# A change to a kernel

A Trainium2 kernel in Tile. Each change is traced through the code before it is run; then its result is given, and at the end why.

## The inputs

From the reference program:

~~~python
D_MODEL = 1024
BATCH = 1
SEQ = 1024
DEPTH = 1
DEC_BATCH = 8
DEC_SEQ = 1
PAST_LEN = 2048
PAGE_SIZE = 128
HEAD_DIM = 64
HEADS_PER_GROUP = 4
ATTN_GROUPS = ((128, 1), (512, 4), (2048, 16))
N_ATTN_GROUPS = len(ATTN_GROUPS)
ATTN_WIDTH = N_ATTN_GROUPS * HEADS_PER_GROUP * HEAD_DIM
ATTN_OUT_WIDTH = HEADS_PER_GROUP * HEAD_DIM
SSM_CH_PER_GROUP = 16
SSM_STATE = 64
SSM_WIDTH = D_MODEL // 2
SSM_GROUPS = SSM_WIDTH // SSM_CH_PER_GROUP
D_FF = 2816
DT_MIN = 0.01
DT_MAX = 0.1
RMS_EPS = 1e-6
Q_BLOCK = 128
COL_Q = SSM_WIDTH
COL_K = COL_Q + ATTN_WIDTH
COL_V = COL_K + ATTN_WIDTH
COL_GATE_SSM = COL_V + ATTN_WIDTH
COL_GATE_ATTN = COL_GATE_SSM + D_MODEL
IN_WIDTH = COL_GATE_ATTN + D_MODEL
kernel_name = "gated_s5_dilated_attn_macaron_step"
~~~

The reference program's inputs, by name, type and shape:

~~~text
x_prompt: float32 [1, 1024, 1024]
x_sample: float32 [8, 1, 1024]
cache_kv_w128: float32 [1, 8, 128, 2, 4, 64]
cache_kv_w512: float32 [1, 8, 512, 2, 4, 64]
cache_kv_w2048: float32 [1, 8, 2048, 2, 4, 64]
state_ssm_re: float32 [1, 8, 32, 64]
state_ssm_im: float32 [1, 8, 32, 64]
g_ffn1: float32 [1, 1024]
w1_gate: float32 [1, 1024, 2816]
w1_up: float32 [1, 1024, 2816]
w1_down: float32 [1, 2816, 1024]
g_mix: float32 [1, 1024]
w_in: float32 [1, 1024, 4864]
g_q: float32 [1, 3, 64]
g_k: float32 [1, 3, 64]
ssm_a_re: float32 [1, 32, 64]
ssm_a_im: float32 [1, 32, 64]
ssm_log_dt: float32 [1, 32]
ssm_b_re: float32 [1, 32, 64, 16]
ssm_b_im: float32 [1, 32, 64, 16]
ssm_c_re: float32 [1, 32, 16, 64]
ssm_c_im: float32 [1, 32, 16, 64]
ssm_d: float32 [1, 512]
w_glu: float32 [1, 512, 512]
b_glu: float32 [1, 512]
w_ssm_proj: float32 [1, 512, 1024]
w_attn_proj: float32 [1, 256, 1024]
w_o: float32 [1, 1024, 1024]
g_ffn2: float32 [1, 1024]
w2_gate: float32 [1, 1024, 2816]
w2_up: float32 [1, 1024, 2816]
w2_down: float32 [1, 2816, 1024]
~~~

## The kernel

This version passes the check below. Parts that the changes do not touch are left out, as marked.

~~~python
import math
from contextlib import ExitStack
import numpy as np
import concourse.bass as bass
import concourse.tile as tile
from concourse import mybir
F32 = mybir.dt.float32
F32R = mybir.dt.float32r
I32 = mybir.dt.int32
AF = mybir.ActivationFunctionType
ALU = mybir.AluOpType
PSUM = bass.MemoryType.PSUM
D = 1024
KT = 8
NT = 1032
CH = 344
# ... lines 17 to 22 stand in the diff
LN2 = math.log(2.0)
RC = (0.9999999722595986, -0.5000001942512718, 0.3752462980896746, -0.31223542387747644)
WIN = (128, 512, 2048)
DIL = (1, 4, 16)
GB = (1, 1, 1, 1, 1, 1, 1, 0)
# ... lines 28 to 32 left out
XB = 5
# ... lines 34 to 41 left out
INS = ['x_prompt', 'x_sample', 'cache_kv_w128', 'cache_kv_w512', 'cache_kv_w2048', 'state_ssm_re', 'state_ssm_im',
       'g_ffn1', 'w1_gate', 'w1_up', 'w1_down', 'g_mix', 'w_in', 'g_q', 'g_k', 'ssm_a_re', 'ssm_a_im', 'ssm_log_dt',
       'ssm_b_re', 'ssm_b_im', 'ssm_c_re', 'ssm_c_im', 'ssm_d', 'w_glu', 'b_glu', 'w_ssm_proj', 'w_attn_proj', 'w_o',
       'g_ffn2', 'w2_gate', 'w2_up', 'w2_down']
# ... lines 46 to 50 left out
class Step:
# ... lines 52 to 54 left out
    def consts(s):
# ... lines 56 to 58 left out
        s.ident = s.cst.tile([128, 128], F32, name="ident")
        nc.vector.tensor_scalar(s.ident, ip, 0.0, None, op0=ALU.is_equal)
        s.ones = s.cst.tile([128, 128], F32, name="ones")
# ... lines 62 to 70 left out
        s.gains = s.cst.tile([128, 3, KT], F32, name="gains")
        for z, nm in enumerate(('g_ffn1', 'g_mix', 'g_ffn2')):
            nc.gpsimd.dma_start(s.gains[:, z], s.i[nm].rearrange("o (k p) -> p (o k)", p=128))
        s.gqk = s.cst.tile([128, 2, 3], F32, name="gqk")
        for z, nm in enumerate(('g_q', 'g_k')):
# ... lines 76 to 80 left out
    def rsq(s, pool, p, scale, n=CH):
        nc = s.nc
        v, r0, t, e = (pool.tile([128, CH], F32, name=f"rs{z}", bufs=1)[:, :n] if n == CH else
                       pool.tile([128, n], F32, name=f"rn{z}", bufs=2) for z in range(4))
        nc.scalar.activation(v, p, AF.Identity, scale=scale, bias=s.eps)
        nc.scalar.activation(r0, v.bitcast(I32), AF.Exp, scale=-0.5 * LN2 / 8388608.0, bias=s.seed)
        nc.scalar.activation(t, r0, AF.Square)
        nc.vector.tensor_mul(v, v, t)
        nc.vector.tensor_scalar(e, v, 1.0, None, op0=ALU.subtract)
        nc.vector.tensor_scalar(t, e, RC[3], RC[2], op0=ALU.mult, op1=ALU.add)
        nc.vector.tensor_mul(t, t, e)
        nc.vector.scalar_tensor_tensor(t, t, RC[1], e, op0=ALU.add, op1=ALU.mult)
        nc.vector.scalar_tensor_tensor(e, t, RC[0], r0, op0=ALU.add, op1=ALU.mult)
        return e
    def norm(s, pool, c, z, xT, ah, al):
        nc = s.nc
        ss = pool.tile([128, CH], F32, name="ss", bufs=1)
        for k in range(KT):
            if k == 0:
                nc.scalar.activation(ss, xT[c][:, k], AF.Square)
            else:
                sq = pool.tile([128, CH], F32, name="sq", bufs=2)
                nc.scalar.activation(sq, xT[c][:, k], AF.Square)
                (nc.gpsimd if k <= PN[z] else nc.vector).tensor_add(ss, ss, sq)
        p = s.pt.tile([128, 512], F32, name="pT")
        nc.tensor.matmul(p[:, :CH], s.ones, ss, start=True, stop=True)
        s.scaled(pool, c, z, xT, ah, al, s.rsq(pool, p[:, :CH], 1.0 / D))
# ... lines 108 to 114 left out
    def loadw(s, src, k=KT, d=0):
        nc = s.nc
        raw = s.wp.tile([128, KT, 128], F32, name="raw", bufs=2)
        dst = raw[:, :k]
        nc.sync.dma_start(dst.rearrange("p (d k) q -> p d (k q)", d=d) if d else dst, src)
        s.shift()
        h = s.wp.tile([128, KT, 128], F32R, name="wh", bufs=4)
        l = s.wp.tile([128, KT, 128], F32R, name="wl", bufs=4)
        with s.tc.high_priority(offset=WP):
            nc.scalar.copy(h[:, :k], raw[:, :k])
            nc.vector.tensor_sub(l[:, :k], raw[:, :k], h[:, :k])
        return h, l
    def colw(s, w, c0, k=KT):
        return s.loadw(w[0].rearrange("(k p) f -> p k f", p=128)[:, :, c0:c0 + 128], k)
    def mm3(s, p, W, A, kts, first=True, last=True):
# ... lines 130 to 137 left out
    def dense(s, W, c, kts=None, A=None):
        p = s.pm.tile([128, 512], F32, name="pm")
        s.mm3(p[:, :CH], W, A or (s.ah[c], s.al[c]), kts or [(k, k) for k in range(KT)])
        return p[:, :CH]
    def new_act(s):
        s.ah = [s.act.tile([128, KT, CH], F32R, name=f"ah{c}") for c in range(NCH)]
        s.al = [s.act.tile([128, KT, CH], F32R, name=f"al{c}") for c in range(NCH)]
    def ffn(s, hp, tmp, wg, wu, wd, xT, after, fill=None, lg=4):
        nc = s.nc
        H = {}
        def gateup(f):
            Wg, Wu = s.pre or (s.colw(wg, 128 * f), s.colw(wu, 128 * f))
            s.pre = None
            hh = hp.tile([128, NCH, CH], F32R, name="hh")
            hl = hp.tile([128, NCH, CH], F32R, name="hl")
            for c in range(NCH):
                pg, pu = s.dense(Wg, c), s.dense(Wu, c)
                h = tmp.tile([128, CH], F32, name="h")
                nc.scalar.activation(h, pg, AF.Silu)
                nc.vector.tensor_mul(h, h, pu)
                nc.scalar.copy(hh[:, c], h)
                nc.vector.tensor_sub(hl[:, c], h, hh[:, c])
            H[f] = hh, hl
        def down(fs):
            W = [s.loadw(wd[0][128 * f:128 * f + 128, :].rearrange("p (m q) -> p m q", q=128)) for f in fs]
            last = fs[-1] == NF - 1
            if last:
                order = [(m, c) for c in range(NCH) for m in range(KT)]
            else:
                order = [(m, c) for m in range(KT) for c in range(NCH)]
            for m, c in order:
                p = s.pm.tile([128, 512], F32, name="pm")[:, :CH]
                for i, f in enumerate(fs):
                    s.mm3(p, W[i], H[f], [(m, c)], i == 0, i == len(fs) - 1)
                nc.vector.scalar_tensor_tensor(xT[c][:, m], p, 0.5, xT[c][:, m], op0=ALU.mult, op1=ALU.add)
                if last:
                    after(c, m)
        for f in range(0, NF, 2):
            gateup(f)
            gateup(f + 1)
            if f and f < NF - 2:
                down((f - 2, f - 1))
            if fill:
                fill(f // 2)
        if lg < 4:
            down(range(NF - 4, NF - lg))
        down(range(NF - lg, NF))
    def pexp(s, out, x, t):
        V = s.nc.vector
# ... lines 187 to 189 left out
        V.tensor_scalar(k, k, MAGIC, None, op0=ALU.subtract)
# ... lines 191 to 195 left out
        V.tensor_scalar(ki, k, 127.0, 8388608.0, op0=ALU.add, op1=ALU.mult)
        V.scalar_tensor_tensor(out, p, 1.0, ki.bitcast(F32), op0=ALU.add, op1=ALU.mult)
    def ssm_pools(s, pp, tp):
        def t(sh, dt=F32, pool=None):
# ... lines 200 to 209 left out
        V = nc.vector
        t, _ = s.ssm_pools(tp, tp)
# ... lines 212 to 216 left out
        pa = s.pt.tile([128, 512], F32, name="pT")
        for h in range(2):
            nc.tensor.transpose(pa[:, 32 * h:32 * h + 32], a2[:, h], s.ident[:32, :32])
        are, aim = t([128, 32]), t([128, 32])
# ... lines 221 to 230 left out
        V.tensor_scalar(k, k, MAGIC, None, op0=ALU.subtract)
        c1, c2 = 6.28125, float(np.float32(1.9350051879882812e-3))
# ... lines 233 to 235 left out
        sn, cs = t([128, 32]), t([128, 32])
# ... lines 237 to 294 left out
        V = nc.vector
# ... lines 296 to 311 left out
            pc = s.pt.tile([128, 512], F32, name="pT")
# ... lines 313 to 330 left out
            pc = s.pt.tile([128, 512], F32, name="pT")
# ... lines 332 to 347 left out
    def ssm_tables(s, tp, tmp, n):
        nc = s.nc
        V, P = nc.vector, nc.gpsimd
# ... lines 351 to 360 left out
            return tmp.tile([128, CH], F32, name=nm, bufs=2 if nm in ("sq", "xn") else 1)[:, :sh]
        for g0 in (4 * n - 4, 4 * n - 2):
# ... lines 363 to 368 left out
            L = 1
# ... lines 370 to 401 left out
            pb = s.pt.tile([128, 2, 2, 128], F32, name="pT")
# ... lines 403 to 422 left out
        V, P = nc.vector, nc.gpsimd
        g0 = 4 * bt
        sl = slice(g0, g0 + 4)
        def T(nm, sh, bufs=2):
# ... lines 427 to 435 left out
        U = T("U", [128, 4, 144])
# ... lines 437 to 441 left out
        w, VT, w2 = T("w", [128, 4, 128], 1), T("VT", [128, 4, 128], 1), T("w2", [128, 4, 128], 1)
# ... lines 443 to 445 left out
            pv = s.pt.tile([128, 2, 144], F32, name="pT")
# ... lines 447 to 461 left out
        S = T("S", [128, 4, 137])
# ... lines 463 to 468 left out
        Y = T("Y", [128, 4, 136])
        for h in range(2):
            py = s.pt.tile([128, 2, 136], F32, name="pT")
# ... lines 472 to 499 left out
        p = s.pt.tile([128, 512], F32, name="pT")
# ... lines 501 to 505 left out
        p = s.pt.tile([128, 512], F32, name="pT")
# ... lines 507 to 515 left out
        V = nc.vector
        ip, ev = tp.tile([128, 256], I32, name="aip"), tp.tile([128, 128], I32, name="aev")
# ... lines 518 to 521 left out
        V.tensor_scalar(s.m12, f, 0.0, NEG, op0=ALU.is_lt, op1=ALU.mult)
        V.tensor_scalar(f, f, 128.0, NEG, op0=ALU.is_gt, op1=ALU.mult)
# ... lines 524 to 526 left out
        V.tensor_scalar(s.m3, s.m3, NEG, None, op0=ALU.mult)
# ... lines 528 to 535 left out
        two = (b > 0) if g == 0 else (b % 2 == 1) if g == 1 else False
# ... lines 537 to 543 left out
            p = s.pt.tile([128, 4, 128], F32, name="pT")
# ... lines 545 to 565 left out
            p = s.pt.tile([128, 4, 128], F32, name="pT")
# ... lines 567 to 577 left out
        p = s.pt.tile([128, 512], F32, name="pT")
# ... lines 579 to 586 left out
    def unit(s, ap, hp, g, qT, kT, vx):
        nc = s.nc
        V = nc.vector
        st_, nm = ap.tile([128, 2, 2, 8], F32, name="st"), ap.tile([128, 2, 8], F32, name="nm")
        mx, dn = st_[:, 0], st_[:, 1]
        num = ap.tile([128, 8, 128], F32, name="num", bufs=NUM)
        for b in range(8):
# ... lines 594 to 606 left out
            pt = s.pt.tile([128, 2, 2, 128], F32, name="pT")
# ... lines 608 to 612 left out
            acc = s.pacc.tile([128, 128], F32, name="acc")
            for h in range(2):
                hs = slice(64 * h, 64 * h + 64)
# ... lines 616 to 618 left out
        pm = s.pt.tile([128, 512], F32, name="pT")
# ... lines 620 to 624 left out
    def combine(s, ap, hp, nums):
        nc = s.nc
        V = nc.vector
# ... lines 628 to 630 left out
        for z in range(2):
            for g in range(3):
# ... lines 633 to 635 left out
                else:
                    r, n = 4 * g, 32 // g
                    for h in range(2):
                        src = s.m_d[hp, g, z, h]
                        if g == 1:
                            src = src.rearrange("(r f) n -> r (f n)", f=2)
# ... lines 642 to 649 left out
        w = ap.tile([16, 3, 128], F32, name="cw", bufs=1)
# ... lines 651 to 667 left out
        for hf in range(2):
            acc = s.ao[:, hp, 512 * hf:512 * hf + 512]
# ... lines 670 to 677 left out
    def sample_att(s, ap, hp):
        nc = s.nc
        V = nc.vector
        f0 = 128 * hp
# ... lines 682 to 703 left out
        ev = big()
        nc.sync.dma_start(ev[:3], s.s_d[2].rearrange("b (g f) -> g b f", g=3)[:, :, f0:f0 + 128])
        ps = s.pt.tile([128, 512], F32, name="pT")
# ... lines 707 to 714 left out
        V.tensor_reduce(dn, P, op=ALU.add, axis=mybir.AxisListType.X)
        V.reciprocal(dn, dn)
        V.tensor_scalar(P, P, dn, None, op0=ALU.mult)
        pt = s.pt.tile([128, 4, 16], F32, name="pT")
# ... lines 719 to 725 left out
        for hf in range(2):
            px = s.pt.tile([128, 4, 128], F32, name="pT")
            for b in range(4 * hf, 4 * hf + 4):
                for g in range(3):
                    nc.tensor.matmul(px[:2, b % 4], PT[:, g, 2 * b:2 * b + 2], vs[g][:, b], start=g == 0, stop=False)
                nc.tensor.matmul(px[:2, b % 4], PT[:3, 3, 2 * b:2 * b + 2], ev[:3, b], start=False, stop=True)
            nc.scalar.copy(o2[:, 4 * hf:4 * hf + 4], px[:2])
        po = s.pt.tile([128, 8, 2], F32, name="pT")
        for b in range(8):
            nc.tensor.transpose(po[:, b], o2[:, b], s.ident[:2, :2])
        for h in range(2):
            nc.vector.tensor_copy(s.ao[64 * h:64 * h + 64, hp, 1024:1032], po[64 * h:64 * h + 64, :, h])
    def run(s):
        tc, nc, i = s.tc, s.nc, s.i
        with ExitStack() as ctx:
            def pool(c, name, bufs=1, **kw):
                return c.enter_context(tc.tile_pool(name=name, bufs=bufs, reuse_waits="tile", **kw))
            s.u_d = tc.dram_tile([32, 8, 16, 128], F32, name="u_d")
            s.us_d = tc.dram_tile([512, 8], F32, name="us_d")
            s.y_d = tc.dram_tile([512, NT], F32, name="y_d")
            s.yg_d = tc.dram_tile([512, NT], F32, name="yg_d")
            s.g_d = tc.dram_tile([16, 128, NCH, CH], F32, name="g_d")
            s.m_d = tc.dram_tile([2, 3, 2, 2, 8, 128], F32, name="m_d")
            s.w_d = tc.dram_tile([2, 2, 8, 3, 128], F32, name="w_d")
            s.p_d = tc.dram_tile([128, 32], F32, name="p_d")
            s.ha_d = tc.dram_tile([128, 2, 8, 32], F32, name="ha_d")
            s.b_d = tc.dram_tile([128, 32, 128], F32, name="b_d")
            s.c_d = tc.dram_tile([128, 32, 144], F32, name="c_d")
            s.t_d = tc.dram_tile([32, 16, 240], F32, name="t_d")
# ... lines 755 to 762 stand in the diff
                if n:
                    s.pn = pool(c, "pn", n, space=PSUM)
                    s.pacc = pool(c, "pacc", acc, space=PSUM)
                    s.ps = pool(c, "ps", sc, space=PSUM)
            s.consts()
            copies = []
            for g in (2, 1, 0):
                for b in range(8):
                    n = WIN[g] - 1
                    for r0 in range(0, n, 256):
                        r1 = min(n, r0 + 256)
                        copies.append((s.o[7 + g][0, b, r0:r1].rearrange("r x h d -> r (x h d)"),
                                       i['cache_kv_w%d' % WIN[g]][0, b, r0 + 1:r1 + 1].rearrange("r x h d -> r (x h d)")))
            s.loads = 0
            def shift():
                s.loads += 1
# ... lines 779 to 784 stand in the diff
                xT = [xp.tile([128, KT, CH], F32, name=f"xT{c}") for c in range(NCH)]
                s.new_act()
                def first():
                    s.pre = s.colw(i['w1_gate'], 0), s.colw(i['w1_up'], 0)
                with ExitStack() as c_:
                    s.load_x(pool(c_, "xrp"), xT, first)
                stp = pool(c1, "stp")
                hp = pool(c1, "hp", 4)
                def after(c, m):
                    if m < KT - 1:
                        return
                    if c == 0:
                        s.new_act()
# ... lines 798 to 812 stand in the diff
        for b in range(9):
            n = 128 if b < 8 else 8
            xr = tmp.tile([128, D], F32, name="xr", bufs=XB)
            nc.sync.dma_start(xr[:n], s.i['x_prompt'][0, 128 * b:128 * b + 128, :] if b < 8 else s.i['x_sample'][:, 0, :])
            if b == 2:
                first()
            ss, sq = tmp.tile([128, 1], F32, name="xs", bufs=2), tmp.tile([128, D], F32, name="xq", bufs=1)
            if n < 128:
                nc.vector.memset(ss, 1.0)
            nc.scalar.activation(sq[:n], xr[:n], AF.Square, accum_out=ss[:n])
            r = s.rsq(tmp, ss, 1.0 / D, 1)
            dg = tmp.tile([128, 128], F32, name="dg", bufs=2)
            nc.vector.tensor_scalar(dg, s.ident, r, None, op0=ALU.mult)
            c0 = 128 * b
            pieces = []
            while c0 < 128 * b + n:
                c = c0 // CH
                c1 = min((c + 1) * CH, 128 * b + n)
                pieces.append((c, slice(c0 - c * CH, c1 - c * CH), slice(c0 - 128 * b, c1 - 128 * b)))
                c0 = c1
            for c, cs, bs in pieces:
                if c not in R:
                    R[c] = s.pm.tile([128, 512], F32, name="pm")
                nc.tensor.matmul(R[c][:, cs], s.ones, dg[:, bs], start=True, stop=True)
            for hf in range(2):
                p = s.pt.tile([128, 4, 128], F32, name="pT")
                for k in range(4):
                    nc.tensor.transpose(p[:, k, :n], xr[:n, (hf * 4 + k) * 128:(hf * 4 + k + 1) * 128], s.ident[:n, :n])
                for c, cs, bs in pieces:
# ... lines 842 to 864 stand in the diff
        for c in range(NCH):
            p = s.dense(W, c)
            g = gp.tile([128, CH], F32, name="gt", bufs=2)
            nc.scalar.activation(g, p, AF.Tanh, scale=0.5)
            nc.sync.dma_start(s.g_d[m][:, c], g)
    def qk_tile(s, ap, tmp, z, hp, g):
        nc = s.nc
        W = s.colw(s.i['w_in'], 512 + 768 * z + 256 * g + 128 * hp)
        t = ap.tile([128, NT], F32, name="qT" if z == 0 else "kT")
        for c in range(NCH):
            p = s.dense(W, c)
            tc_ = t[:, CH * c:CH * c + CH]
            nc.scalar.copy(tc_, p)
            sq = tmp.tile([128, CH], F32, name="rs0", bufs=1)
            nc.scalar.activation(sq, tc_, AF.Square)
            p2 = s.pn.tile([128, 512], F32, name="pT" if s.pn is s.pt else "pn")
            nc.tensor.matmul(p2[:, :CH], s.bones, sq, start=True, stop=True)
            r = s.rsq(tmp, p2[:, :CH], 1.0 / 64)
            nc.vector.scalar_tensor_tensor(tc_, tc_, s.gqk[:, z, g:g + 1], r, op0=ALU.mult, op1=ALU.mult)
        return t
    def v_tile(s, ap, hp, g):
        W = s.colw(s.i['w_in'], 512 + 1536 + 256 * g + 128 * hp)
        t = ap.tile([128, NT], F32, name="vT", bufs=1)
# ... lines 888 to 894 stand in the diff
        def gates(n):
            for _ in range(n):
                s.gate(gp, s.ngate)
                s.ngate += 1
        def head(hp, g):
# ... lines 900 to 910 stand in the diff
                        psum(c, 3, 5)
                        s.pn = s.pt
                        with ExitStack() as c_:
                            s.att_setup(pool(c_, "atmp"))
                        up, kp = pool(c, "up"), pool(c, "kp")
                        s.ssm_setup(kp)
                        sp = pool(c, "sp", 2)
                        for m in range(4):
                            s.u_tile(up, m)
                        for bt in range(8):
                            s.ssm_batch(sp, bt)
                            gates(GB[bt])
                        s.ssm_finish(sp)
                        hd = head(0, 0)
                    with ExitStack() as c:
                        psum(c, 3, 5)
                        s.glu(pool(c, "glup"))
                        gates(GG)
                    ap = pool(cp, "ap", 2)
                    with ExitStack() as c:
                        psum(c, 3, 1, 1, 1, 1)
                        order = [(hp, g) for hp in range(2) for g in range(3)]
                        for n, (hp, g) in enumerate(order):
# ... lines 934 to 938 left out
                            nums.append(s.unit(ap, hp, g, qT, kT, vx))
                            if n < 5:
                                hd = head(*order[n + 1])
# ... lines 942 to 945 left out
                with ExitStack() as c:
                    psum(c, 5, 3)
                    yp = pool(c, "yp", side="right")
                    s.combine(ap, 1, nums)
# ... lines 950 to 976 stand in the diff
        ut, us = up.tile([128, 8, 128], F32, name="ut"), up.tile([128, 8], F32, name="us", bufs=2)
        for ch in range(NCH):
            p = s.dense(W, ch)
            nn = 43 if ch < 2 else 42
            nc.scalar.copy(ut[:, :, 43 * ch:43 * ch + nn].rearrange("p j n -> p n j"),
                           p[:, :8 * nn].rearrange("p (n j) -> p n j", j=8))
            if ch == 2:
                nc.scalar.copy(us, p[:, 336:344])
# ... lines 985 to 989 left out
    def ssm_proj(s, ap, tmp, yp):
        nc = s.nc
        gh, gl = yp.tile([128, 4, NT], F32R, name="gh"), yp.tile([128, 4, NT], F32R, name="gl")
        ys = ap.tile([128, 4, 8], F32, name="ys", bufs=1)
        nc.sync.dma_start(ys, s.yg_d.rearrange("(m p) n -> p m n", p=128)[:, :, 1024:1032])
        for m in range(4):
            parts = [(ys[:, m], gh[:, m, 1024:1032], gl[:, m, 1024:1032])]
            for hf in range(2):
                y = ap.tile([128, 4, 128], F32, name="P", bufs=2)
                nc.sync.dma_start(y, s.yg_d[128 * m:128 * m + 128, 512 * hf:512 * hf + 512].rearrange("p (j n) -> p j n", j=4))
                parts.append([y.rearrange("p j n -> p n j")] + [
                    t[:, m, 0:1024].rearrange("p (n j) -> p n j", j=8)[:, :, 4 * hf:4 * hf + 4] for t in (gh, gl)])
            for a, h, l in parts:
                nc.scalar.mul(h, a, 0.5)
                nc.vector.scalar_tensor_tensor(l, a, 0.5, h.bitcast(F32), op0=ALU.mult, op1=ALU.subtract)
        s.part = [s.act.tile([128, KT, CH], F32, name=f"ah{c}") for c in range(NCH)]
        for m in range(KT):
            W = s.colw(s.i['w_ssm_proj'], 128 * m, 4)
            for ch in range(NCH):
                cs = slice(CH * ch, CH * ch + CH)
                g = tmp.tile([128, CH], F32, name=f"rs{(3 * m + ch) % 4}", bufs=1)
                nc.sync.dma_start(g, s.g_d[m][:, ch])
                p = s.dense(W, ch, [(k, k) for k in range(4)], (gh[:, :, cs], gl[:, :, cs]))
                nc.vector.scalar_tensor_tensor(s.part[ch][:, m], g, 1.0, p, op0=ALU.add, op1=ALU.mult)
    def attn_proj(s, tmp, oh, ol, ch):
        nc = s.nc
        cs = slice(CH * ch, CH * ch + CH)
# ... lines 1017 to 1023 stand in the diff
            nc.vector.scalar_tensor_tensor(g, g, 1.0, p, op0=ALU.add, op1=ALU.mult)
# ... lines 1025 to 1040 stand in the diff
def kernel(**inputs):
    import concourse.bacc as _bacc
    from concourse.bass_utils import run_bass_kernel_spmd as _run
    nc = _bacc.Bacc("TRN2", target_bir_lowering=False, num_devices=1)
    arrays, args = {}, []
    for name in INS:
        a = np.ascontiguousarray(inputs[name])
        arrays[f"in_{name}_dram"] = a
        args.append(nc.dram_tensor(f"in_{name}_dram", a.shape, mybir.dt.from_np(a.dtype), kind="ExternalInput").ap())
    for i, shape in enumerate(OUTS):
        args.append(nc.dram_tensor(f"out_{i}_dram", shape, F32, kind="ExternalOutput").ap())
# ... lines 1052 to 1055 left out
~~~

## The check

Each version is built for the chip and then run in the instruction-level simulator with its race detector on. The run must end, and the outputs must be finite and agree with the reference within bounds. A version can fail by a data race, a semaphore race, a deadlock, NaN or inf, wrong values, a read of memory that it has not written, or a refusal by the build. The simulator fills memory that was never written with NaN and refuses most reads of bytes that still belong to an earlier tile. Tile gives a tile its slot at its first write; tiles of one tag take their slots in the order in which the code first writes them, while other ready work may be reordered; a deadlock over slots is found when the kernel is built.

## Change 1, to the kernel above

~~~diff
--- before.py
+++ after.py
@@ -17,6 +17,7 @@
 NCH = 3
 DFF = 2816
 NF = DFF // 128
+NP = NF // 2
 EPS = 1e-6
 NEG = -1e30
 MAGIC = 12582912.0
@@ -755,8 +756,8 @@
             s.r_d = tc.dram_tile([128, 32, 2, 128], F32, name="r_d")
             s.s_d = tc.dram_tile([3, 8, 768], F32, name="s_d")
             s.x_d = tc.dram_tile([NCH, 128, KT, CH], F32, name="x_d")
+            s.hs_d = tc.dram_tile([9, NP, 128, 2, CH], F32, name="hs_d")
             s.cst = pool(ctx, "cst")
-            s.wp = pool(ctx, "wp")
             s.act = pool(ctx, "act")
             def psum(c, a, b, n=0, acc=0, sc=0):
                 s.pm, s.pt = pool(c, "pm", a, space=PSUM), pool(c, "pt", b, space=PSUM)
@@ -779,6 +780,8 @@
                 if copies and s.loads > SH:
                     tc.keep_in_program_order(nc.scalar.dma_start(*copies.pop(0)))
             s.shift = shift
+            s.cw = ExitStack()
+            s.wp = pool(s.cw, "wp")
             with ExitStack() as c1:
                 psum(c1, 6, 2)
                 xp, tmp = pool(c1, "xp"), pool(c1, "tmp", 2)
@@ -798,15 +801,24 @@
                     s.norm(tmp, c, 1, xT, s.ah, s.al)
                     nc.sync.dma_start(s.x_d[c], xT[c])
                 s.ffn(hp, tmp, i['w1_gate'], i['w1_up'], i['w1_down'], xT, after, lambda n: s.ssm_tables(stp, tmp, n), LG)
-            with ExitStack() as c4:
-                xT, tmp = s.mix(psum, c4)
-                psum(c4, 6, 2)
-                hpc = ExitStack()
-                hp = pool(hpc, "hp2", 4)
-                s.ffn(hp, tmp, i['w2_gate'], i['w2_up'], i['w2_down'], xT, lambda c, m: s.store_x(tmp, xT, c, m))
-                while copies:
-                    shift()
-                hpc.close()
+            s.mix(psum)
+            s.wq, s.nq = pool(ctx, "wq"), 0
+            psum(ctx, 6, 2)
+            with ExitStack() as c6:
+                hp = pool(c6, "hp2")
+                c2, c01 = ExitStack(), ExitStack()
+                x2, tmp, x01 = pool(c2, "x2"), pool(c2, "tmp2", 2), pool(c01, "x01")
+                xT = [(x2 if c == 2 else x01).tile([128, KT, CH], F32, name=f"xT{c}") for c in range(NCH)]
+                s.join(pool, tmp, xT)
+                s.ep = pool(ctx, "ep", side="right")
+                s.wprep(i['w2_gate'], i['w2_up'])
+                s.out_norm(tmp, xT)
+                c01.close()
+                s.ep2 = pool(ctx, "ep2", side="right")
+                s.ffn_up(pool, c6, c2, hp)
+            s.ffn_down(pool(ctx, "wd", side="right"), pool(ctx, "yo"), i['w2_down'])
+            while copies:
+                shift()
     def load_x(s, tmp, xT, first):
         nc = s.nc
         R = {}
@@ -842,23 +854,6 @@
                     (nc.vector.tensor_copy if hf else nc.scalar.copy)(xT[c][:, 4 * hf:4 * hf + 4, cs], p[:, :, bs])
             if b in (2, 5, 8):
                 s.scaled(tmp, b // 3, 0, xT, s.ah, s.al, R[b // 3][:, :CH])
-    def store_x(s, tmp, xT, c, m):
-        nc = s.nc
-        if m % 4 < 3:
-            return
-        f0 = 128 * (m - 3)
-        for t0 in range(0, CH, 128):
-            n = min(128, CH - t0)
-            xr = tmp.tile([128, 4, 128], F32, name="xr", bufs=6)
-            p = s.pt.tile([128, 4, 128], F32, name="pT")
-            for k in range(4):
-                nc.tensor.transpose(p[:n, k], xT[c][:, m - 3 + k, t0:t0 + n], s.ident)
-            (nc.vector.tensor_copy if t0 == 128 else nc.scalar.copy)(xr[:n], p[:n])
-            g0 = c * CH + t0
-            k = min(n, 1024 - g0)
-            nc.sync.dma_start(s.o[0][0][g0:g0 + k, f0:f0 + 512], xr[:k].rearrange("p a b -> p (a b)"))
-            if k < n:
-                nc.sync.dma_start(s.o[1][:, 0, f0:f0 + 512], xr[k:n].rearrange("p a b -> p (a b)"))
     def gate(s, gp, m):
         nc = s.nc
         W = s.colw(s.i['w_in'], 2816 + 128 * m)
@@ -888,7 +883,7 @@
         for c in range(NCH):
             s.nc.scalar.copy(t[:, CH * c:CH * c + CH], s.dense(W, c))
         return t
-    def mix(s, psum, ctx):
+    def mix(s, psum):
         tc, nc, i = s.tc, s.nc, s.i
         def pool(c, name, bufs=1, **kw):
             return c.enter_context(tc.tile_pool(name=name, bufs=bufs, reuse_waits="tile", **kw))
@@ -900,11 +895,12 @@
             qT, kT, vT = s.qk_tile(qp, tmp, 0, hp, g), s.qk_tile(qp, tmp, 1, hp, g), s.v_tile(qp, hp, g)
             return qT, kT, vT, s.make_v(qp, hp, g, vT)
         s.ngate = 0
-        with ExitStack() as c2:
-            aop = pool(c2, "aop", side="right")
+        with s.cw:
+            s.cao = ExitStack()
+            aop = pool(s.cao, "aop", side="right")
             s.ao = aop.tile([128, 2, NT], F32, name="ao")
-            gp, tmp = pool(c2, "gp", side="right"), pool(c2, "tmpq", 2, side="right")
             with ExitStack() as cp:
+                gp, tmp = pool(cp, "gp", side="right"), pool(cp, "tmpq", 2, side="right")
                 with ExitStack() as c0:
                     qp = pool(c0, "qp", 2, side="right")
                     with ExitStack() as c:
@@ -950,27 +946,55 @@
                     gates(16 - s.ngate)
                     s.sample_att(ap, 1)
                     s.ssm_proj(ap, tmp, yp)
-            xp, tmp2 = pool(ctx, "xp2"), pool(ctx, "tmp2", 2)
-            xT = [xp.tile([128, KT, CH], F32, name=f"xT{c}") for c in range(NCH)]
-            with ExitStack() as c:
-                psum(c, 6, 2)
-                yp = pool(c, "yp", side="right")
-                oh, ol = yp.tile([128, 2, NT], F32R, name="oh"), yp.tile([128, 2, NT], F32R, name="ol")
-                for hp in range(2):
-                    nc.scalar.copy(oh[:, hp], s.ao[:, hp])
-                    nc.vector.tensor_sub(ol[:, hp], s.ao[:, hp], oh[:, hp])
-                for c in range(NCH):
-                    nc.sync.dma_start(xT[c], s.x_d[c])
-                s.ah, s.al = [None] * NCH, [None] * NCH
-                s.attn_proj(tmp, oh, ol, 0)
-                s.attn_proj(tmp, oh, ol, 1)
-                s.wo(tmp2, xT, 0)
-                s.attn_proj(tmp, oh, ol, 2)
-                s.wo_norm(tmp2, xT, 0)
-                for c in (1, 2):
-                    s.wo(tmp2, xT, c)
-                    s.wo_norm(tmp2, xT, c)
-        return xT, tmp2
+    def join(s, pool, tmp, xT):
+        nc = s.nc
+        for c in range(NCH):
+            nc.sync.dma_start(xT[c], s.x_d[c])
+        s.ah, s.al = [None] * NCH, [None] * NCH
+        wa = [s.i['w_attn_proj'][0].rearrange("(k p) f -> p k f", p=128)[:, :, 512 * z:512 * z + 512] for z in range(2)]
+        wo = [s.i['w_o'][0].rearrange("(k p) f -> p k f", p=128)[:, :, 128 * m:128 * m + 128] for m in range(KT)]
+        s.wj = s.stream([(w, 2) for w in wa] * 2 + [(w, 0) for w in wo] + [(w, 2) for w in wa] + [(w, 0) for w in wo] * 2)
+        with s.cao as c:
+            yp = pool(c, "yp", side="right")
+            oh, ol = yp.tile([128, 2, NT], F32R, name="oh"), yp.tile([128, 2, NT], F32R, name="ol")
+            for hp in range(2):
+                nc.scalar.copy(oh[:, hp], s.ao[:, hp])
+                nc.vector.tensor_sub(ol[:, hp], s.ao[:, hp], oh[:, hp])
+            s.attn_proj(tmp, oh, ol, 0)
+            s.attn_proj(tmp, oh, ol, 1)
+            s.wo(xT, 0)
+            s.attn_proj(tmp, oh, ol, 2)
+    def stream(s, srcs):
+        nc = s.nc
+        q = []
+        def get(src, d):
+            n = s.nq
+            s.nq += 1
+            raw = s.wq.tile([128, KT, 128], F32, name=f"r{n % 5}")
+            nc.sync.dma_start(raw.rearrange("p (d k) q -> p d (k q)", d=d) if d else raw, src)
+            s.shift()
+            h, l = (s.wq.tile([128, KT, 128], F32R, name=f"w{(2 * n + z) % 10}") for z in range(2))
+            s.parts(raw, h, l)
+            return h, l
+        for a in srcs[:2]:
+            q.append(get(*a))
+        for n in range(len(srcs)):
+            if n + 2 < len(srcs):
+                q.append(get(*srcs[n + 2]))
+            yield q.pop(0)
+    def out_norm(s, tmp, xT):
+        side = []
+        def step(n):
+            for _ in range(n):
+                while side and next(side[0], 0) == 0:
+                    side.pop(0)
+        side.append(s.wo_norm(tmp, xT, 0))
+        s.wo(xT, 1, step)
+        side.append(s.prep[0])
+        side.append(s.wo_norm(tmp, xT, 1))
+        s.wo(xT, 2, step)
+        step(99)
+        s.norm2 = s.wo_norm(tmp, xT, 2)
     def u_tile(s, up, m):
         nc = s.nc
         W = s.colw(s.i['w_in'], 128 * m)
@@ -1017,7 +1041,7 @@
         s.ah[ch], s.al[ch] = (s.act.tile([128, KT, CH], F32R, name=nm) for nm in (("al0", "al1"), ("al2", "ah0"), ("ah1", "al0"))[ch])
         for m in range(KT):
             if m % 4 == 0:
-                W = s.loadw(s.i['w_attn_proj'][0].rearrange("(k p) f -> p k f", p=128)[:, :, 128 * m:128 * m + 512], 8, 2)
+                W = next(s.wj)
             g = tmp.tile([128, CH], F32, name=f"rs{m % 4}", bufs=1)
             nc.sync.dma_start(g, s.g_d[8 + m][:, ch])
             p = s.dense(W, ch, [(4 * k + m % 4, k) for k in range(2)], (oh[:, :, cs], ol[:, :, cs]))
@@ -1025,16 +1049,450 @@
             (nc.gpsimd if m % PA == 1 else nc.vector).tensor_add(g, g, s.part[ch][:, m])
             nc.scalar.copy(s.ah[ch][:, m], g)
             (nc.gpsimd if m % PS == 1 else nc.vector).tensor_sub(s.al[ch][:, m], g, s.ah[ch][:, m])
-    def wo(s, tmp, xT, c):
+    def wo(s, xT, c, step=None):
         nc = s.nc
         A = s.ah[c], s.al[c]
         for m in range(KT):
-            W = s.colw(s.i['w_o'], 128 * m)
-            p = s.dense(W, c, A=A)
+            p = s.dense(next(s.wj), c, A=A)
             nc.vector.scalar_tensor_tensor(xT[c][:, m], p, 0.5, xT[c][:, m], op0=ALU.mult, op1=ALU.add)
+            if step:
+                step(2)
+    SLOT = {'B11': 'al1', 'B21': 'ah2', 'B22': 'al2', 'T1': 'ah0', 'T2': 'e0', 'T3': 'e1', 'T4': 'al0', 'D0': 'ah1', 'D1': 'e2'}
+    def slot(s, name, sh, dt):
+        return (s.ep2 if name == 'e2' else s.ep if name[0] == 'e' else s.act).tile(sh, dt, name=name)
+    def parts(s, x, hi, lo):
+        s.nc.scalar.copy(hi, x)
+        s.nc.vector.tensor_sub(lo, x, hi)
     def wo_norm(s, tmp, xT, c):
-        s.ah[c], s.al[c] = (s.act.tile([128, KT, CH], F32R, name=nm) for nm in (("al1", "ah2"), ("al2", "ah0"), ("ah1", "al0"))[c])
-        s.norm(tmp, c, 2, xT, s.ah, s.al)
+        nc = s.nc
+        V = nc.vector
+        nc.gpsimd.dma_start(s.x_d[c], xT[c])
+        ss = tmp.tile([128, CH], F32, name="ss", bufs=1)
+        for k in range(KT):
+            if k == 0:
+                nc.scalar.activation(ss, xT[c][:, k], AF.Square)
+            else:
+                sq = tmp.tile([128, CH], F32, name="sq", bufs=2)
+                nc.scalar.activation(sq, xT[c][:, k], AF.Square)
+                (V if k % 2 else nc.gpsimd).tensor_add(ss, ss, sq)
+            if k % 4 == 3:
+                yield 1
+        p = s.pt.tile([128, 512], F32, name="pT")
+        nc.tensor.matmul(p[:, :CH], s.ones, ss, start=True, stop=True)
+        r = s.rsq(tmp, p[:, :CH], 1.0 / D)
+        yield 1
+        for k in range(KT):
+            V.scalar_tensor_tensor(xT[c][:, k], xT[c][:, k], s.gains[:, 2, k:k + 1], r, op0=ALU.mult, op1=ALU.mult)
+            if k % 4 == 3:
+                yield 1
+        lo, hi = xT[c][:, 0:4], xT[c][:, 4:8]
+        def put(name, x):
+            s.ops[name] = t = s.slot(s.SLOT[name], [128, 2, 4, CH], F32R)
+            s.parts(x, t[:, 0], t[:, 1])
+        if c == 0:
+            s.ops, s.xn0 = {}, (lo, hi)
+            put('B11', lo)
+            yield 1
+            put('B21', hi)
+        elif c == 1:
+            b11, b21 = s.xn0
+            V.tensor_sub(b11, lo, b11)
+            V.tensor_sub(lo, hi, lo)
+            yield 1
+            put('B22', hi)
+            yield 1
+            V.tensor_sub(hi, hi, b11)
+            put('T2', hi)
+            yield 1
+            put('T3', lo)
+            yield 1
+            put('T1', b11)
+            yield 1
+            V.tensor_sub(b21, b21, hi)
+            put('T4', b21)
+        else:
+            put('D0', lo)
+            yield 1
+            put('D1', hi)
+    def wsl(s, n, sh=None, dt=F32R):
+        return (s.wq if n[0] != 'x' else s.wd).tile(sh or [128, KT, 128], dt, name=n)
+    def wprep(s, wg, wu):
+        V = s.nc.vector
+        s.W = [{} for _ in range(NF)]
+        def steps(f):
+            W = s.W[f]
+            raw = []
+            for z, w in enumerate((wg, wu)):
+                r = s.wsl(f"r{(2 * f + 2 + z) % 4}", dt=F32)
+                s.nc.sync.dma_start(r, w[0].rearrange("(k p) f -> p k f", p=128)[:, :, 128 * f:128 * f + 128])
+                s.shift()
+                raw.append(r)
+            g, u = raw
+            def put(names, x, n):
+                h, l = s.wsl(f"w{n}"), s.wsl(f"w{n + 1}")
+                s.parts(x, h, l)
+                for k, n in enumerate(names):
+                    W[n] = h[:, 4 * k:4 * k + 4], l[:, 4 * k:4 * k + 4]
+            yield 1
+            put(('A11', 'A12'), g, 2 * (f % 2))
+            yield 1
+            S = s.wsl("r4", dt=F32)
+            V.tensor_add(S[:, 0:4], u[:, 0:4], u[:, 4:8])
+            V.tensor_sub(S[:, 4:8], S[:, 0:4], g[:, 0:4])
+            yield 1
+            put(('S1', 'S2'), S, 4)
+            yield 1
+            V.tensor_sub(S[:, 0:4], g[:, 0:4], u[:, 0:4])
+            V.tensor_sub(S[:, 4:8], g[:, 4:8], S[:, 4:8])
+            yield 1
+            put(('S3', 'S4'), S, 6)
+            yield 1
+            put(('A21', 'A22'), u, 8)
+        s.prep = [steps(f) for f in range(NF)]
+    def mmk(s, p, W, B, n, first=True):
+        nc = s.nc
+        for k in range(n):
+            for z, (w, a) in enumerate(((0, 0), (0, 1), (1, 0))):
+                nc.tensor.matmul(p, W[w][:, k], B[:, a, k], start=first and k == 0 and z == 0, stop=k == n - 1 and z == 2,
+                                 skip_group_check=True)
+    def ffn_up(s, pool, ctx, first, hp):
+        nc = s.nc
+        V = nc.vector
+        O = s.ops
+        todo = [s.norm2]
+        ct = ExitStack()
+        ap, sp = pool(ct, "upt"), None
+        def step(n=1):
+            for _ in range(n):
+                while todo and next(todo[0], 0) == 0:
+                    todo.pop(0)
+        def bank():
+            return s.pm.tile([128, 512], F32, name="pm")[:, :CH]
+        def u(nm, bufs=1):
+            return ap.tile([128, CH], F32, name=nm, bufs=bufs)
+        def second(j, h1, h2):
+            def put(i, n, x):
+                t = sp.tile([128, 2, 2, CH], F32R, name="hs", bufs=2)
+                s.parts(x, t[:, :n, 0], t[:, :n, 1])
+                nc.gpsimd.dma_start(s.hs_d[i:i + n, j].rearrange("i p z n -> p i (z n)"),
+                                    t[:, :n].rearrange("p i z n -> p i (z n)").bitcast(F32))
+            put(4, 2, h1[:, 0::2])
+            yield 1
+            T = sp.tile([128, 4, CH], F32, name="hT", bufs=1)
+            V.tensor_sub(T[:, 0], h1[:, 1], h1[:, 0])
+            V.tensor_sub(T[:, 1], h2[:, 1], T[:, 0])
+            yield 1
+            put(0, 2, T[:, 0:2])
+            yield 1
+            V.tensor_sub(T[:, 2], h2[:, 1], h1[:, 1])
+            V.tensor_sub(T[:, 3], h2[:, 0], T[:, 1])
+            yield 1
+            put(2, 2, T[:, 2:4])
+            yield 1
+            put(6, 2, h2[:, 0:2])
+            yield 1
+            put(8, 1, h2[:, 2:3])
+        H = {}
+        def direct(f, nxt=lambda: None):
+            W, h = s.W[f], H[f]
+            pg, pu = bank(), bank()
+            s.mmk(pg, W['A11'], O['D0'], 4)
+            s.mmk(pg, W['A12'], O['D1'], 4, False)
+            sl = u("sl", 2)
+            nc.scalar.activation(sl, pg, AF.Silu)
+            step()
+            nxt()
+            nxt()
+            s.mmk(pu, W['A21'], O['D0'], 4)
+            s.mmk(pu, W['A22'], O['D1'], 4, False)
+            V.tensor_mul(h[:, 2], sl, pu)
+        for f in range(NF):
+            W = s.W[f]
+            if f == 2:
+                ct.close()
+                first.close()
+                sp, ap = pool(ctx, "upa"), pool(ctx, "upb")
+            H[f] = h = hp.tile([128, NCH, CH], F32, name="h", bufs=3)
+            def nxt():
+                if f + 1 < NF:
+                    next(s.prep[f + 1])
+            nxt()
+            a = bank()
+            s.mmk(a, W['A11'], O['B11'], 4)
+            p1 = u("p1")
+            nc.scalar.copy(p1, a)
+            if f != 1:
+                next(s.prep[f], None)
+            b = bank()
+            s.mmk(b, W['S2'], O['T2'], 4)
+            U = u("U")
+            V.tensor_add(U, b, p1)
+            step()
+            d = bank()
+            s.mmk(d, W['S3'], O['T3'], 4)
+            v = u("v")
+            V.tensor_add(v, d, U)
+            step()
+            c = bank()
+            s.mmk(c, W['S1'], O['T1'], 4)
+            c22 = u("c22")
+            V.tensor_add(c22, c, v)
+            if f != 1:
+                nxt()
+            s.mmk(a, W['A12'], O['B21'], 4, False)
+            sl = u("sl", 2)
+            nc.scalar.activation(sl, a, AF.Silu)
+            step()
+            if f == 1:
+                step(20)
+                direct(0)
+                next(s.prep[1], None)
+                nxt()
+            def p4():
+                s.mmk(d, W['A22'], O['T4'], 4, False)
+                c21 = u("cc", 2)
+                V.tensor_add(c21, d, U)
+                V.tensor_mul(h[:, 0], sl, c21)
+            def p3():
+                s.mmk(c, W['S4'], O['B22'], 4, False)
+                c12 = u("cc", 2)
+                V.tensor_add(c12, c, U)
+                nc.scalar.activation(c12, c12, AF.Silu)
+                V.tensor_mul(h[:, 1], c12, c22)
+            x, y = (p3, p4) if f == 1 else (p4, p3)
+            x()
+            if f != 1:
+                nxt()
+                nxt()
+            y()
+            if f == 1:
+                nxt()
+                nxt()
+            step()
+            if f:
+                direct(f, nxt)
+            else:
+                step(2)
+                nxt()
+                nxt()
+            if f % 2:
+                todo.append(second(f // 2, H[f - 1], h))
+        step(20)
+    def ffn_down(s, wd, yo, w):
+        nc = s.nc
+        V = nc.vector
+        s.wd = wd
+        GR = [list(range(0, 4)), list(range(4, 8)), list(range(8, NP))]
+        HI = {'P5': 0, 'P6': 1, 'P7': 2, 'P4': 3, 'P1': 4, 'd1': 5, 'P2': 6, 'P3': 7, 'd2': 8}
+        A = {}
+        for nm, x, y in (('ah0', 'P1', 'P2'), ('ah1', 'P5', 'P6'), ('ah2', 'P7', 'P4'), ('al1', 'lo', 'hi'), ('al0', 'P3', 'x')):
+            t = s.slot(nm, [128, 2, 4, CH], F32)
+            A[x], A[y] = t[:, 0], t[:, 1]
+        todo = []
+        hn, rn, sn = [0], [0], [0]
+        def step(n=1):
+            for _ in range(n):
+                while todo and next(todo[0], 0) == 0:
+                    todo.pop(0)
+        def hload(name, js):
+            q = nc.sync if hn[0] < 4 else nc.gpsimd
+            t = s.slot(('e0', 'e1', 'e2', 'al2')[hn[0] % 4], [128, 4, 2, CH], F32R)
+            hn[0] += 1
+            q.dma_start(t[:, :len(js)].rearrange("p j z n -> p j (z n)").bitcast(F32),
+                        s.hs_d[HI[name], js[0]:js[0] + len(js)].rearrange("j p z n -> p j (z n)"))
+            return t
+        SETS = {'wa': ('w0', 'w1', 'x0', 'x1'), 'wb': ('w4', 'w5', 'w6', 'w7'), 'ws': ('w2', 'w3', 'w8', 'w9'),
+                'rd': ('r0', 'r1', 'r2', 'r3', 'r4', 'x2', 'x3', 'x4', 'x5')}
+        def wsplit(x, nm, e):
+            if nm == 'ws':
+                e = sn[0] % 4
+                sn[0] += 1
+            if nm == 'wc':
+                n = SETS['rd'][(rn[0] + e) % 9]
+            else:
+                n = SETS[nm][e]
+            t = s.wsl(n, [128, 2, 4, 128])
+            h, l = t[:, 0], t[:, 1]
+            s.parts(x, h.rearrange("p m q -> p (m q)"), l.rearrange("p m q -> p (m q)"))
+            return h, l
+        def run(terms, ev, order=0):
+            p = [s.pm.tile([128, 512], F32, name="pm")[:, :CH] for _ in range(4)]
+            n = len(terms)
+            terms = list(enumerate(terms))
+            for e, m in ([(e, m) for m in range(4) for e in range(n)] if order else [(e, m) for e in range(n) for m in range(4)]):
+                W, t, jj = terms[e][1]
+                for z, (wz, az) in enumerate(((0, 0), (0, 1), (1, 0))):
+                    nc.tensor.matmul(p[m], W[wz][:, m], t[:, jj, az], start=e == 0 and z == 0, stop=e == n - 1 and z == 2,
+                                     skip_group_check=True)
+                if order and e == n - 1:
+                    ev(m, p[m])
+            if not order:
+                for m in range(4):
+                    ev(m, p[m])
+            step(3)
+        def acc(name, g):
+            def ev(m, p):
+                if g == 0:
+                    (V.tensor_copy if m % 2 else nc.scalar.copy)(A[name][:, m], p)
+                else:
+                    V.tensor_add(A[name][:, m], p, A[name][:, m])
+            return ev
+        def half(y, x):
+            V.scalar_tensor_tensor(y, x, 0.5, y, op0=ALU.mult, op1=ALU.add)
+        def out(c, mh, y, ms=range(4)):
+            ms = list(ms)
+            n4 = len(ms)
+            for t0 in range(0, CH, 128):
+                n = min(128, CH - t0)
+                xr = yo.tile([128, 4, 128], F32, name="xr", bufs=3)
+                p = s.pt.tile([128, 4, 128], F32, name="pT")
+                for k, m in enumerate(ms):
+                    nc.tensor.transpose(p[:n, k], y[:, m, t0:t0 + n], s.ident)
+                (V.tensor_copy if t0 == 128 and n4 < 4 else nc.scalar.copy)(xr[:n, :n4], p[:n, :n4])
+                g0 = c * CH + t0
+                k = min(n, 1024 - g0)
+                f0 = 512 * mh + 128 * ms[0]
+                f1 = f0 + 128 * n4
+                nc.sync.dma_start(s.o[0][0][g0:g0 + k, f0:f1], xr[:k, :n4].rearrange("p a b -> p (a b)"))
+                if k < n:
+                    nc.sync.dma_start(s.o[1][:, 0, f0:f1], xr[k:n, :n4].rearrange("p a b -> p (a b)"))
+        def plus(name, c, mh):
+            nc.sync.dma_start(A['x'], s.x_d[c][:, 4 * mh:4 * mh + 4])
+            V.scalar_tensor_tensor(A[name], A[name], 0.5, A['x'], op0=ALU.mult, op1=ALU.add)
+        def early():
+            plus('lo', 2, 0)
+            yield 1
+            plus('hi', 2, 1)
+            yield 1
+            V.tensor_add(A['P2'], A['P1'], A['P2'])
+            plus('P2', 0, 0)
+            yield 1
+        def u12(x, y):
+            V.tensor_add(A[x], A[x], A[y])
+        def late():
+            u12('P6', 'P1')
+            yield 1
+            u12('P3', 'P6')
+            u12('P3', 'P5')
+            yield 1
+            plus('P3', 1, 0)
+            yield 1
+            u12('P7', 'P6')
+            u12('P5', 'P7')
+            yield 1
+            plus('P5', 1, 1)
+            yield 1
+            u12('P4', 'P7')
+            plus('P4', 0, 1)
+        half0, half1 = slice(0, 512), slice(512, 1024)
+        for g, js in enumerate(GR):
+            last = g == len(GR) - 1
+            raw = [[None, None] for _ in js]
+            for z in range(2):
+                for e, j in enumerate(js):
+                    x = s.wsl(SETS['rd'][rn[0] % 9], [128, D], F32)
+                    rn[0] += 1
+                    nc.sync.dma_start(x, w[0][128 * (2 * j + z):128 * (2 * j + z) + 128, :])
+                    s.shift()
+                    raw[e][z] = x
+            def ops(z, h, nm):
+                return [wsplit(r[z][:, h], nm, e) for e, r in enumerate(raw)]
+            def two(X, Y, t):
+                return [(W[z], t[z], e) for e, W in enumerate(zip(X, Y)) for z in range(2)]
+            def S(nm, e, f):
+                x = wd.tile([128, 512], F32, name=nm)
+                f(x, raw[e])
+                return x
+            def sums():
+                return [S(f"S{e}", e, lambda x, r: V.tensor_add(x, r[0][:, half1], r[1][:, half1])) for e in range(len(js))]
+            def prod(X, name, nm="ws"):
+                t = hload(name, js)
+                return [((wsplit(x, nm, e) if nm else x), t, e) for e, x in enumerate(X)]
+            if not last:
+                A1 = ops(0, half0, "wa")
+                run(prod(A1, 'P1', None), acc('P1', g))
+                A2 = ops(1, half0, "wb")
+                run(prod(A2, 'P2', None), acc('P2', g))
+                td = hload('d1', js), hload('d2', js)
+                run(two(A1, A2, td), acc('lo', g))
+                A1, A2 = ops(0, half1, "wa"), ops(1, half1, "wb")
+                run(two(A1, A2, td), acc('hi', g))
+                if g == 1:
+                    todo.append(early())
+                run(prod(A2, 'P4', None), acc('P4', g))
+                X = sums()
+                run(prod(X, 'P5'), acc('P5', g))
+                for r, x in zip(raw, X):
+                    V.tensor_sub(x, x, r[0][:, half0])
+                run(prod(X, 'P6'), acc('P6', g))
+                t = hload('P7', js)
+                W3 = []
+                for e in range(len(js)):
+                    x = S(f"S{4 + e % 2}", e, lambda x, r: V.tensor_sub(x, r[0][:, half0], r[0][:, half1]))
+                    W3.append((wsplit(x, "ws", e), t, e))
+                run(W3, acc('P7', g))
+                for r, x in zip(raw, X):
+                    V.tensor_sub(x, r[1][:, half0], x)
+                run(prod(X, 'P3'), acc('P3', g))
+                if g == 1:
+                    todo.append(late())
+                continue
+            p1, u, v = A['P1'], A['P6'], A['P7']
+            A1 = ops(0, half0, "wa")
+            X = sums()
+            run(prod(A1, 'P1', None), lambda m, p: nc.scalar.copy(p1[:, m], p))
+            W = prod(X, 'P5')
+            def ev(m, p):
+                half(A['P3'][:, m], p)
+                half(A['P5'][:, m], p)
+            step(20)
+            run(W, ev)
+            for r, x in zip(raw, X):
+                V.tensor_sub(x, x, r[0][:, half0])
+            W = prod(X, 'P6')
+            def ev(m, p):
+                V.tensor_add(u[:, m], p, p1[:, m])
+            run(W, ev)
+            X3 = [S(f"S{3 + e}", e, lambda x, r: V.tensor_sub(x, r[0][:, half0], r[0][:, half1])) for e in range(len(js))]
+            W = prod(X3, 'P7')
+            def ev(m, p):
+                V.tensor_add(v[:, m], p, u[:, m])
+            run(W, ev)
+            half(A['P5'], v)
+            out(1, 1, A['P5'])
+            half(A['P4'], v)
+            A22 = ops(1, half1, "wb")
+            W = prod(A22, 'P4', None)
+            def ev(m, p):
+                half(A['P4'][:, m], p)
+            run(W, ev)
+            out(0, 1, A['P4'])
+            for r, x in zip(raw, X):
+                V.tensor_sub(x, r[1][:, half0], x)
+            W = prod(X, 'P3')
+            half(A['P3'], u)
+            def ev(m, p):
+                half(A['P3'][:, m], p)
+            run(W, ev)
+            out(1, 0, A['P3'])
+            A12 = ops(1, half0, "wc")
+            W = prod(A12, 'P2', None)
+            half(A['P2'], p1)
+            def ev(m, p):
+                half(A['P2'][:, m], p)
+            run(W, ev)
+            out(0, 0, A['P2'])
+            td = hload('d1', js), hload('d2', js)
+            A21 = ops(0, half1, "ws")
+            def ev(m, p):
+                half(A['lo'][:, m], p)
+            run(two(A1, A12, td), ev)
+            out(2, 0, A['lo'])
+            def ev(m, p):
+                half(A['hi'][:, m], p)
+                if m % 2:
+                    out(2, 1, A['hi'], (m - 1, m))
+            run(two(A21, A22, td), ev, 1)
 def step_kernel(tc, *aps):
     ins = dict(zip(INS, aps[:len(INS)]))
     Step(tc, ins, aps[len(INS):]).run()
~~~

### Trace

1. Hunks in order.
 - `NP = NF // 2` = 11.
 - DRAM tile `hs_d` [9,11,128,2,344] is added, and `wp` moves from `ctx` into `s.cw`.
 - `run`: `mix` no longer returns xT. `wq` (one buffer per tag), `psum(ctx, 6, 2)`, `hp2`, `x2`, `tmp2`, `x01`, `ep`, `ep2`, `wd` and `yo` are new.
 - `store_x` goes. `mix` keeps `aop` in `s.cao`; `gp` and `tmpq` move into `cp`.
 - `join`, `stream` and `out_norm` are new: tags r0..r4 and w0..w9 of `wq`.
 - `attn_proj` and `wo` take weights by `next(s.wj)`.
 - `wo_norm` becomes a generator filling nine operands in `act`, `ep` and `ep2`. `wprep`, `mmk`, `ffn_up` and `ffn_down` are new.

2. Pool nesting. The left side stacks cst, act, wq, hp2, x2, tmp2, x01. `c01.close()` drops x01, then `upt` opens; at f == 2 `ct.close()` and `first.close()` drop upt, tmp2 and x2 in stack order. The right side has aop, then yp, both closed by `with s.cao`, then ep, ep2 and wd. Each side closes last-in first-out, so nesting is sound.

3. Space in `join`, bytes per partition: act 6*11008 = 66048; wq 15*4096 = 61440; h 3*4128 = 12384; x2 11008; x01 22016; tmp2 (ss, two sq, four rs) 7*1376 = 9632; ao 8256; oh and ol 16512. The sum is 207296. The Trainium skill's SBUF page gives about 208 KiB usable, so about 5,500 is left for `cst`. Printed constants there are ident 512, ones 512, gains 96 and gqk 24; the rest of `consts` is left out. A refusal for space is neither shown nor excluded.

4. Does the changed `act` use collide? `attn_proj` places its outputs as (al0, al1), (al2, ah0), (ah1, al0), with part[0..2] in ah0..ah2. Chunk 1 takes ah0 after part[0] was read; chunk 2 takes ah1 after part[1], and al0 after `wo(xT, 0)`. B11 goes to al1 and B21 to ah2 during `wo(xT, 1)`, whose inputs are al2 and ah0. Those slots can be freed.

5. Consumption of `s.wj`. The list has 2*2 + 8 + 2 + 16 = 30 entries. attn_proj 0 takes 0 and 1; attn_proj 1 takes 2 and 3; wo(0) takes 4..11; attn_proj 2 takes 12 and 13; wo(1) takes 14..21; wo(2) takes 22..29. No entry is missing. `if n + 2 < len(srcs): q.append(get(*srcs[n + 2]))` stands before the yield, so obtaining entry n first emits the load and split of n+2.

6. Slots of the stream: entry n uses r{n%5} and w{(2n)%10}, w{(2n+1)%10}. Entry 24 uses r4, w8, w9; entry 25 uses r0, w0, w1; entry 27 uses r2, w4, w5; entry 29 uses r4, w8, w9. `s.nq` starts at 0 and only `get` raises it, so these numbers hold.

7. Steps inside wo(1). `side` holds only wo_norm(0): 2 + 1 + 2 + 1 = 6 yields. The eight `step(2)` calls finish it and pop it. Side is empty at the end of wo(1).

8. Steps inside wo(2). `side.append(s.prep[0])` comes before `side.append(s.wo_norm(tmp, xT, 1))`, so prep[0] goes first.
 - m = 0: `next(s.wj)` emits entry 24 and returns 22. Then `step(2)`: the first resume loads raw tiles r2 and r3; the second runs `put(('A11', 'A12'), g, 2 * (f % 2))`, which with f = 0 writes w0 and w1.
 - m = 1: `next(s.wj)` emits entry 25, whose tiles are again named w0 and w1, then the S and S1/S2 steps run (r4, w4, w5).
 - m = 2: entry 26 takes w2 and w3; then S3/S4 are put in w6 and w7.
 - m = 3: the resume puts A21/A22 in w8 and w9 and ends.
 - m = 5: entry 29 asks for w8 and w9.

 Both users draw from the same pool: `wsl` returns `s.wq` for any name not starting with x, and `wq` has one buffer. Repeated names do share a slot here, as `stream` itself depends on for 30 entries.

9. Can the A11 tile in w0 be released before entry 25 must be written? Its readers include, at f = 0, `s.mmk(a, W['A11'], O['B11'], 4)`, and `direct(0)`, called at f == 1, with `s.mmk(pg, W['A11'], O['D0'], 4)`. So w0 is held until direct(0) has read it. The operand D0 is written by `put('D0', lo)` in wo_norm(2), where lo is xT[2][:, 0:4] after normalisation. That needs the sum of squares over all eight k of xT[2], each updated by `wo(xT, 2)`. The m = 3 update of wo(2) uses entry 25, the one waiting for w0.

10. The ring is therefore: entry 25's first write of w0 waits for release of A11; release waits for the direct(0) matmul; that waits for D0; D0 waits for xT[2] complete; xT[2] waits for the m = 3 matmuls of wo(2); those read entry 25. Could the scheduler write entry 25 first? No: tiles of one tag are first written in code order, and A11 is emitted at m = 0 while entry 25 is emitted at m = 1. No priority or reordering of ready work breaks this. The same ring exists on w1, on w4/w5 with entry 27 (S1 is emitted at m = 1, entry 27 at m = 3) and on w8/w9 with entry 29, since A21 is also read by direct(0) against D0.

11. Raw tiles in the same span: r2 and r3 are taken by prep[0] before entries 27 and 28, r4 by S before entry 29. Their readers are only splits, but the split of u writes w8/w9, free after entry 24 is used, so r tags alone form no ring. T4 on al0: wo_norm(1) has 10 yields, 6 + 10 = 16, so T4 is emitted in `step(99)` after the last read of al0 by wo(2). That one is clean.

12. Remaining places. In `mmk(..., skip_group_check=True)`, a, c and d lie each in its own bank from `bank()`, so no other group's start clears their bits, and the second half uses start=False. In code order, up to four `pm` banks are live of six. PSUM sources for V ops number one each. In `second`, `h1[:, 0::2]` selects planes 0 and 2, written into hs_d 4 and 5 (P1 and d1 in `HI`), which match. `hload` reads hs_d on sync for the first four loads and gpsimd afterwards, through a tracked DRAM tile. Nothing here is met earlier than the ring.

13. Weighing. The ring of step 10 rests on printed lines, on every schedule, and involves only slot assignment, so it should surface when the kernel is built, as a deadlock over slots w0/w1. The space question of step 3 is only possible. The forecast is a deadlock found by the build.

Verdict before the run: it deadlocks (chance of passing: 4 in 100).

### Result

The version deadlocked.

~~~text
DeadlockException: Deadlock detected!
Tile r0_17062 (needed by I-17063, InstDMACopy from kernel.py::1127) is waiting for a slot of tag 'r0' (without tag= or offset=, a tile's tag is its name) of pool 'wq' (bufs=1); all of that tag's slots are held by r0_16759.
Tile w0_16761 (needed by I-16763, InstTensorCopy from kernel.py::1064) is waiting for a slot of tag 'w0' (without tag= or offset=, a tile's tag is its name) of pool 'wq' (bufs=1); all of that tag's slots are held by w0_16755.
Tile r1_17490 (needed by I-17491, InstDMACopy from kernel.py::1127) is waiting for a slot of tag 'r1' (without tag= or offset=, a tile's tag is its name) of pool 'wq' (bufs=1); all of that tag's slots are held by r1_17064.
Tile r2_17239 (needed by I-17240, InstDMACopy from kernel.py::1127) is waiting for a slot of tag 'r2' (without tag= or offset=, a tile's tag is its name) of pool 'wq' (bufs=1); all of that tag's slots are held by r2_16836.
Tile w4_16838 (needed by I-16840, InstTensorCopy from kernel.py::1064) is waiting for a slot of tag 'w4' (without tag= or offset=, a tile's tag is its name) of pool 'wq' (bufs=1); all of that tag's slots are held by w4_16794.
Tile r4_17198 (needed by I-17199, InstTensorTensor from kernel.py::1140) is waiting for a slot of tag 'r4' (without tag= or offset=, a tile's tag is its name) of pool 'wq' (bufs=1); all of that tag's slots are held by r4_16947.
Tile r3_17241 (needed by I-17242, InstDMACopy from kernel.py::1127) is waiting for a slot of tag 'r3' (without tag= or offset=, a tile's tag is its name) of pool 'wq' (bufs=1); all of that tag's slots are held by r3_16896.
Tile w8_16949 (needed by I-16951, InstTensorCopy from kernel.py::1064) is waiting for a slot of tag 'w8' (without tag= or offset=, a tile's tag is its name) of pool 'wq' (bufs=1); all of that tag's slots are held by w8_16868.
[cut]
~~~

## Trying a fix

Steps 8 to 10 found the ring: w0_16761, needed by I-16763 and held by w0_16755, is entry 25 behind A11. w4_16838 behind w4_16794 and w8_16949 behind w8_16868 are its twins; the r lines follow, and the message is cut. `prep[0]` must follow the stream. Separately, `late` reads `P1` only after the last group overwrites it.

~~~diff
--- before.py
+++ after.py
@@ -991,7 +991,7 @@
         side.append(s.wo_norm(tmp, xT, 0))
         s.wo(xT, 1, step)
-        side.append(s.prep[0])
         side.append(s.wo_norm(tmp, xT, 1))
         s.wo(xT, 2, step)
+        side.append(s.prep[0])
         step(99)
         s.norm2 = s.wo_norm(tmp, xT, 2)
@@ -1439,4 +1439,5 @@
                 continue
             p1, u, v = A['P1'], A['P6'], A['P7']
+            step()
             A1 = ops(0, half0, "wa")
             X = sums()
~~~

With all 30 stream entries written first, A11 waits only for finished weights, and direct(0) can get D0. T4 now comes before the m = 6 and 7 products of wo(2); its al0 slot waits on them, and they need nothing from T4. The added `step()` emits `u12('P6', 'P1')` before the last group's copies into P1. Tile counts and space totals stay the same. The left-out constants' space and further faults in the long new tail remain the risks. Chance of passing: 77 in 100.

The patched version passed the check.

The run confirms that emitting `prep[0]` after `wo(2)` removes the slot ring; the patched version was not run on a chip. The patch cures it, but gives up the interleaving of `prep[0]` with the products of `wo(2)` in code order. "its twins" is loose for w4: that ring closes through tag `pm`, not D0. The `P1` hunk agrees with the code, but no run tested it alone.

## Why change 1 failed

The rule is that a tag's tiles are first written in code order and a slot is freed only after its tile's last access, here a read. `wq` has one buffer per tag, so a tile held for `direct(0)` must not stand in front of a weight that D0 needs. On w4 the same rule acts together with the order of `pm` banks.

Before the change the weights came from `loadw` in `wp`, with four buffers each for `wh` and `wl`, and `wo` took and used them one product at a time. No weight for the next phase was held across them.

The `P1` hunk rests on another rule: a generator's reads see the values at the point where it is stepped. `run` calls `ev` before `step(3)`, so `late` would have added the last group's `P1` to `P6` in place of the sum over the first two groups. That is read from the code; no run showed it as a failure.

On a chip. The build stops while the instructions are being ordered, so no program exists and nothing reaches a chip.

The trace in hindsight. The forecast was right, by the true cause; steps 8 to 10 decided it. In step 10, "The same ring exists on w1, on w4/w5 with entry 27" is false for w4/w5 as regards its path. They hold S1/S2, read with T1 and T2, which come from xT[0] and xT[1] and need no D0. That ring closes through the code order of tag `pm`: the banks of wo(2) are first written before those of `ffn_up`. The rings on w1 and w8/w9 hold as described.

Also false is "Their readers are only splits" in step 11: g and u are also read by the vector operations that form S, and S by the subtractions that turn S1/S2 into S3/S4. Those reads wait on nothing later, so the conclusion that the r tags alone form no ring stands. Step 1 calls `hp2` and `tmp2` new, but pools of those names stood in the kernel before the change.

Step 12 did not follow `P1` through the last group of `ffn_down`. The patched version keeps all 15 `wq` tags and passed, so the space doubt of step 3 did not come true.

To carry over. When a side generator is interleaved with a weight stream over the same tags, list each tag's owners in code order and check that no held tile's last reader depends on a later tile that waits for its slot, through data or through the order of another tag.
